# A change to a kernel

A Trainium2 kernel in raw Bass. Each change is traced through the code before it is run; then its result is given, and at the end why.

## The inputs

From the reference program:

~~~python
D_MODEL = 1024
BATCH = 1
SEQ = 512
DEPTH = 4
N_MIXERS = 3
SB_HEAD_DIM = 128
SB_HEADS = D_MODEL // SB_HEAD_DIM
DIFF_HALF_DIM = 128
DIFF_HEADS = D_MODEL // (2 * DIFF_HALF_DIM)
MEM_HEAD_DIM = 64
MEM_HEADS = 4
MEM_LEN = 256
MEM_WIDTH = MEM_HEADS * MEM_HEAD_DIM
MIX_WIDTH = D_MODEL
IN_WIDTH = 3 * MIX_WIDTH + MEM_WIDTH
OUT_IN_WIDTH = MIX_WIDTH + MEM_WIDTH
CONV_WIDTH = 3
D_FF = -(-8 * D_MODEL // (3 * 256)) * 256
BLOCK_Q = 128
N_DIFF = (DEPTH + 1) // 3
N_CONV = DEPTH // 3
NORM_EPS = 1e-6
HEAD_NORM_EPS = 1e-5
LAMBDA_STD = 0.1
DEPTH_2 = 1
D_A = D_MODEL
SGU_CHUNK = 128
SGU_GROUPS = 8
RWKV_HEAD = 64
D_B = D_MODEL
N_HEADS_B = D_B // RWKV_HEAD
LORA_W = _lora_dim(1.8, 0.5)
LORA_A = _lora_dim(1.8, 0.5)
LORA_G = _lora_dim(0.6, 0.8)
C_B = 3 * D_B + LORA_W + LORA_A + LORA_G
P_TOTAL = 2 * D_A + C_B + 2 * D_MODEL
D_FF_2 = 4 * D_MODEL
LN_EPS = 1e-5
GN_EPS = 64e-5
_first_inputs = second_inputs
_narrow_inputs = second_inputs
def setup_inputs(seed=0):
    out = dict(first_inputs(seed))
    for name, value in second_inputs(seed + 1).items():
        if name != "x":
            out[name + "_2"] = value
    return out
def setup_inputs(seed=0):
    import zlib
    import numpy as np
    out = dict(_drawn_inputs(seed))
    spreads = {}
    factors = {}
    for name, (base, spread) in spreads.items():
        noise = np.random.default_rng([zlib.crc32(name.encode()), seed]).standard_normal(out[name].shape)
        drawn = base * np.exp(spread * noise) if base else spread * noise
        out[name] = __import__('jax').numpy.asarray(drawn.astype(out[name].dtype))
    for name, factor in factors.items():
        out[name] = (out[name] * factor).astype(out[name].dtype)
    return out
~~~

## The kernel

This version passes the check below. Parts that the changes do not touch are left out, as marked.

~~~python
import math
from contextlib import ExitStack
import numpy as np
import concourse.bass as bass
from concourse import mybir
F32 = mybir.dt.float32
F32R = mybir.dt.float32r
ALU = mybir.AluOpType
ACT = mybir.ActivationFunctionType
AX = mybir.AxisListType
S_ = 512
D = 1024
KT = D // 128
# ... lines 14 to 53 left out
    def up(self, *keys, by=1):
        self.n += by
        for k in keys:
            self.value[k] = self.n
        return self.handle, by
# ... lines 59 to 63 left out
    def then_inc(self, sem, by):
        return self
# ... lines 66 to 72 left out
    def mm(self, out, l, r, start, stop, skip=False):
        return self.e.matmul(out, l, r, start=start, stop=stop, skip_group_check=skip) if self.e else Nothing()
# ... lines 75 to 125 left out
    def __init__(self, name, W, l, c0, ncols, parts, post, width=256, form="T", ntok=4, norm=None, bank=None, needs=(), gives=(), arg=None, lat=0.0,
                 later=(), dve=0.69):
        self.name, self.W, self.l, self.c0, self.ncols, self.post = name, W, l, c0, ncols, post
# ... lines 129 to 132 left out
        self.width, self.form, self.ntok, self.norm, self.bank, self.needs, self.gives, self.arg = (
            width, form, ntok, norm, bank, tuple(needs), tuple(gives), arg)
# ... lines 135 to 139 left out
        self.parts, self.wait, self.gap, self.hold = (act, dve, pool), wait, gap, hold
        self.group, self.last = group, last
def job_steps(job, grain=2):
    out = []
    for cg in range(job.c0, job.c0 + job.ncols, job.width):
        tiles = job.width // 128 if job.form == "T" else job.ntok
        cols = 0.120 * 3 if job.form == "N" else 0.227 * 3
        if job.form == "T" and job.norm == "mem":
            cols = 0.120 * 3
# ... lines 149 to 221 left out
def diff_steps(l, heads, u):
    out = []
    for h in heads:
# ... lines 225 to 229 left out
        def turn(q):
            return [Step("diff_probs", l, h, q, u, far=0.0, wait=0.0, dve=0.7 + 0.2 * (q + 1), needs=[("exp", l, h, q)], gives=[("probs", l, h, q)]),
                    Step("diff_turn", l, h, q, u, pe=0.11 * (q + 1), far=1.2, needs=[("probs", l, h, q)], gives=[("turned", l, h, q)])]
        out += scores(3) + scores(1) + turn(3) + scores(2) + turn(1) + scores(0) + turn(2) + turn(0)
        out += [Step("diff_values", l, h, u, pe=4.4, lat=3.3, needs=[("turned", l, h, 0)] + ([("mem", l)] if h >= 2 else []), gives=[("free", l, h)]),
# ... lines 235 to 246 left out
def out_jobs(l):
    W = ("w_o", l)
    if KINDS[l] == 2:
        return [Job(("out", l, 1), W, l, 0, D, [(8, 2, "mo", 8), (0, KT, "mix", 0)], "x", norm=2 * l + 1, needs=[("mem", l)],
# ... lines 251 to 253 left out
    return [Job(("out", l, 0), W, l, 0, D, [(0, n, "mix", 0), (8, 2, "mo", 8)], "add", norm=2 * l + 1, needs=some),
            Job(("out", l, 1), W, l, 0, D, [(n, 8 - n, "mix", n)], "x", width=256 if n == 4 else 512, norm=2 * l + 1,
                needs=[("head", l, h) for h in range(n, 8)])]
def qkv_jobs(l):
    W, jobs = ("w_in", l), []
    a = [(0, KT, "a", 0)]
    jobs.append(Job(("mq", l), W, l, 3 * D, 256, a, "mq", norm=2 * l, gives=[("mq", l)], bank=[2, 3]))
    for g in range(4):
# ... lines 262 to 266 left out
        jobs.append(Job(("q", l, g), W, l, 256 * g, 256, a, "q", norm=2 * l, needs=scored, arg=g))
        jobs.append(Job(("k", l, g), W, l, D + 256 * g, 256, a, "k", norm=2 * l, arg=g))
        jobs.append(Job(("v", l, g), W, l, 2 * D + 256 * g, 256, a, "v", form="N", norm=2 * l, needs=free, arg=g, gives=[("qkv", l, g)]))
    return jobs
def conv_jobs(l):
    W, jobs = ("w_in", l), []
    a = [(0, KT, "a", 0)]
    jobs.append(Job(("mq", l), W, l, 3 * D, 256, a, "mq", norm=2 * l, gives=[("mq", l)]))
    for g in range(4):
        jobs.append(Job(("cc", l, g), W, l, D + 256 * g, 256, a, "conv_c", norm=2 * l, arg=g))
        jobs.append(Job(("ch", l, g), W, l, 2 * D + 256 * g, 256, a, "conv_h", norm=2 * l, arg=g))
        jobs.append(Job(("cb", l, g), W, l, 256 * g, 256, a, "conv_b", norm=2 * l, arg=g, needs=[("mem", l)] if g >= 2 else [],
                        gives=[("head", l, 2 * g), ("head", l, 2 * g + 1)]))
    return jobs
def ffn_jobs(l, W1, W2, chunks, up0, gate, up, last, norm, after):
    jobs, c, end = [], 0, sum(chunks[-1])
    a = [(0, KT, "a", 0)]
    for f0, n in chunks:
# ... lines 285 to 296 left out
        if last == "last":
            jobs.append(Job(("down", l, f0), W2, l, 0, D, parts, last if done else "tokens", width=512, form="W", arg=f0))
# ... lines 299 to 301 left out
def pair_steps(p, u):
# ... lines 303 to 323 left out
    for n in range(1, 6):
        out += [vec("rw_level_a", n, pe=0.45, dve=0.84 if n < 5 else 0.0, needs=[("T", p, n - 1)] if n > 1 else []),
                vec("rw_level_z", n - 1, pe=0.45, lat=0.5, dve=0.69, gives=[("Z", p, n - 1)])]
        if n < 5:
            out += [vec("rw_level_b", n, pe=0.45, dve=0.7, needs=[("Z", p, n - 1)], gives=[("T", p, n)])]
    out += [Step("rw_init", p, u, pe=0.5), vec("rw_level_c", 5, pe=0.9, dve=0.7, needs=[("Z", p, 4)], gives=[("Z", p, 5)])]
    out += [vec("rw_solve", pe=1.05, dve=0.75, gap=0.2, hold=True, needs=[("Z", p, 5)]),
# ... lines 331 to 337 left out
def held_jobs():
    W, a = ("w_in_2", 0), [(0, KT, "a", 0)]
    return [Job("held_v", W, "s", D, D, a, "held_v", form="N", norm=9, arg=0),
            Job("held_u", W, "s", 0, D, a, "held", needs=[("end", 0)], norm=9, arg=8),
            Job("held_b", W, "s", C_GATE + D, D, a, "held", needs=[("end", 2)], norm=9, arg=16),
            Job("held_a", W, "s", C_GATE, D, a, "held", needs=[("end", 4)], norm=9, arg=24, gives=[("held",)])]
# ... lines 344 to 346 left out
def the_order():
# ... lines 348 to 351 left out
    for l in range(DEPTH):
        W = ("w_mem_kv", l)
        order_mem += job_steps(Job(("memk", l), W, l, 0, 256, [(0, KT, "mem", 0)], "memk", norm="mem", arg=l))
        order_mem += job_steps(Job(("memv", l), W, l, 256, 256, [(0, KT, "mem", 0)], "memv", form="N", ntok=2, norm="mem", arg=l))
        order_mem += [Step("mem_store", l)]
    load = [Step("begin", lat=17.0), Step("turn_rows", pe=0.35, lat=1.0, gives=["rows"])] + [Step("load_x", k, pe=0.45, lat=1.5) for k in range(KT + 1)]
    stage([0, 1, 2, 3], load, order_mem[:9] + [Step("mem_norm")] + order_mem[9:] + [Step("mem_lambda", needs=["rows"])])
# ... lines 359 to 411 left out
    order, plan, unit, bank = [], [], {}, {}
    for ring, steps in stages:
        turn, later = 0, []
        for s in steps:
# ... lines 416 to 423 left out
            if key not in unit:
                unit[key] = len(plan)
                k0, kc = job.parts[pi][:2]
                plan.append((job.W, k0, kc, cg, job.width))
# ... lines 428 to 435 left out
            order.append(("mm", job, cg, pi, mi, ka, kb, unit[key], bank[tile]))
            if pi == len(job.parts) - 1 and kb == job.parts[pi][1] and (job.form != "N" or mi % 2):
                later = [("evict", job, cg, tile[2], bank[tile])]
# ... lines 439 to 447 left out
FLAT = [(0, 0, 512), (1, 512, 512), (2, 1024, 256)]
class Semaphores:
    def __init__(self, new):
# ... lines 451 to 465 left out
        self.product, self.turned, self.meansq, self.attended = t("product"), t("turned"), t("meansq"), t("attended")
        self.rw_product = [t(f"rw_product{u}") for u in range(2)]
        self.weight_hi, self.norm_hi, self.square, self.rstd = t("weight_hi"), t("norm_hi"), t("square"), t("rstd")
        self.act_evict, self.act_attn, self.act_value, self.act_turn = t("act_evict"), t("act_attn"), t("act_value"), t("act_turn")
        self.rw_act = [t(f"rw_act{u}") for u in range(2)]
        self.weight_lo, self.norm_lo, self.evict, self.operand_lo = t("weight_lo"), t("norm_lo"), t("evict"), t("operand_lo")
# ... lines 472 to 477 left out
class Kernel:
    def __init__(self, d, m, P, sems, order, plan):
        self.d, self.m, self.P, self.S, self.order, self.plan = d, m, P, sems, order, plan
        self.c, self.v, self.st = m["c"], m["v"], m["st"]
        self.ident = m["c"][:, K_IDENT:K_IDENT + 128]
    def bank(self, b):
        return self.P[:, b, :]
# ... lines 485 to 502 left out
    def weights(self, u):
        W, k0, kc, c0, w = self.plan[u]
        s, n = u % NSLOT, kc * w
        return [self.m[x][s][:, 0:n].rearrange("p (k n) -> p k n", n=w) for x in ("hi", "lo")]
def put_row(e, K, sem, t, r, src, n=128):
    rows, k = K.m["rows"], src.shape[0] // n
    e.dma(rows[r:r + k, t, 0:n], src.rearrange("(r p) -> r p", p=n)).then_inc(*sem.up(0, by=16))
def tensor_program(e, K):
    m, P, S, c = K.m, K.P, K.S, K.c
    ident, bank = K.ident, K.bank
# ... lines 513 to 518 left out
    def load_mem():
        e.wait_ge(*S.ident_in.at(0))
        e.wait_ge(*S.gain_in.at(0))
        e.tp(P[:, 3, 0:8], m["gain"][0:8, :], ident[0:8, 0:8]).then_inc(*S.turned.up("gain"))
        freed[3] = (S.evict, "gain")
        e.wait_ge(*S.mem_in.at(0))
        for k in range(KT):
# ... lines 526 to 528 left out
            t.then_inc(*S.turned.up(("mem", k)))
            freed[k] = (S.norm_lo, ("mem", k))
    def turn_rows():
# ... lines 532 to 534 left out
        for i in range(3):
            t = e.tp(P[:, 6, 128 * i:128 * i + 128], m["rows"][:, i, :], ident)
        t.then_inc(*S.turned.up("rows"))
        freed[6] = (S.evict, "rows")
    def load_x(k):
        if k < KT:
# ... lines 541 to 546 left out
            t.then_inc(*S.turned.up(("x", k)))
            freed[b] = (S.evict, ("x", 0, k))
    def mm(job, cg, pi, mi, ka, kb, u, b):
        hi, lo = K.weights(u)
        k0, kc, src, a0 = job.parts[pi]
        H, L = K.operand(src)
        last_part = pi == len(job.parts) - 1
        if pi == 0 and ka == 0 and (job.form != "N" or mi % 2 == 0):
            take(b)
        e.wait_ge(*S.weight_lo.at(u))
        signals = []
        if kb == kc and mi == (job.width // 128 if job.form == "T" else job.ntok) - 1:
            signals.append(("unit", u))
        for k in range(ka, kb):
            if src == "a":
                e.wait_ge(*S.norm_lo.at((job.norm, k0 + k)))
            elif src == "mem":
                e.wait_ge(*S.norm_lo.at(("mem", k0 + k)))
            elif src == "mix" or src == "mo":
                e.wait_ge(*S.dve_value.at((job.l, k0 + k)))
            else:
                e.wait_ge(*S.operand_lo.at((src, job.l, k0 + k)))
            first, last = pi == 0 and k == 0, last_part and k == kc - 1
            if job.form == "T":
                n = H.shape[-1]
                o = bank(b)[:, 0:n]
                wh, wl = hi[:, k, 128 * mi:128 * mi + 128], lo[:, k, 128 * mi:128 * mi + 128]
                e.mm(o, wl, H[:, a0 + k, :], first, False)
                e.mm(o, wh, L[:, a0 + k, :], False, False)
                t = e.mm(o, wh, H[:, a0 + k, :], False, last)
            elif job.form == "W":
                o, ah, al = bank(b), H[:, a0 + k, 128 * mi:128 * mi + 128], L[:, a0 + k, 128 * mi:128 * mi + 128]
                e.mm(o, al, hi[:, k, :], first, False)
                e.mm(o, ah, lo[:, k, :], False, False)
                t = e.mm(o, ah, hi[:, k, :], False, last)
            else:
                o = bank(b)[:, 256 * (mi % 2):256 * (mi % 2) + 256]
                ah, al = H[:, a0 + k, 128 * mi:128 * mi + 128], L[:, a0 + k, 128 * mi:128 * mi + 128]
                e.mm(o, ah, lo[:, k, :], first and mi % 2 == 0, False, True)
                e.mm(o, al, hi[:, k, :], False, False, True)
                t = e.mm(o, ah, hi[:, k, :], False, last, True)
        if last_part and kb == kc and (job.form != "N" or mi % 2):
            tile = mi // 2 if job.form == "N" else mi
            signals.append((job.name, cg, tile))
            freed[b] = (S.act_evict if job.form == "N" else S.evict, (job.name, cg, tile))
        if signals:
            t.then_inc(*S.product.up(*signals))
# ... lines 594 to 607 left out
    def first_mean():
        token_means(9)
        e.wait_ge(*S.square_sum.at(("plain", KT - 1)))
        take(6)
        e.mm(bank(6), K.const(K_MEAN), m["plain"][:, :], True, True).then_inc(*S.meansq.up("plain"))
        freed[6] = (S.rstd, ("plain", "read"))
# ... lines 614 to 628 left out
    def mem_scores(l, n):
# ... lines 630 to 633 left out
        for q in range(2):
            tok = 256 * (n % 2) + 128 * q
            for h in range(2):
                rows = slice(64 * h, 64 * h + 64)
                t = e.mm(P[:, 5 + h, 256 * q:256 * q + 256], m["mq"][rows, ht, tok:tok + 128], km[rows, 256 * ht:256 * ht + 256],
# ... lines 639 to 674 left out
    def stick_turn(l, h, u):
        B, A = 2 + 3 * u, m["sA"][u]
# ... lines 677 to 684 left out
        t.then_inc(*S.attended.up(("turned", l, h)))
        for b in range(3):
            freed[B + b] = (S.act_attn, ("turned", l, h, b))
    def stick_values(l, h, u):
        B, A, g = 2 + 3 * u, m["sP"][u], h // 2
        e.wait_ge(*S.act_attn.at(("turned", l, h, 2)))
# ... lines 691 to 704 left out
    def diff_turn(l, h, q, u):
# ... lines 706 to 711 left out
        freed[b] = (S.act_attn, ("turned", l, h, q))
    def diff_values(l, h, u):
        B, par = 2 + 3 * u, h % 2
        e.wait_ge(*S.act_attn.at(("turned", l, h, 0)))
# ... lines 716 to 731 left out
    def rw_lora(p, u):
        lw, lx, done, B = m["rw"][u]["lw"], m["lx"], S.rw_product[u], 3 * u
# ... lines 734 to 737 left out
        e.mm(bank(B + 1), lw[0:64, 0, :], lx[0:64, 0, :], True, True).then_inc(*done.up((p, "lora_w")))
        e.mm(bank(B + 2), lw[64:128, 0, :], lx[64:128, 0, :], True, True).then_inc(*done.up((p, "lora_a")))
        take(B)
        e.mm(bank(B), lw[:, 1, :], lx[:, 1, :], True, False)
        e.wait_ge(*S.act_evict.at("lora rows"))
        e.wait_ge(*S.operand_lo.at("lora rows"))
        e.wait_ge(*S.rw_dve[u].at((p, "lora_lo")))
        e.mm(bank(B), m["lwX"][u][0:96, :], m["lxT"][0:96, :], False, True).then_inc(*done.up((p, "lora_g")))
        rw_free(u, 1, S.rw_act[u], (p, "lwd"))
        rw_free(u, 2, S.rw_act[u], (p, "aa"))
        rw_free(u, 0, S.rw_act[u], (p, "g"))
    def rw_square(p, u):
        e.wait_ge(*S.rw_act[u].at((p, "kk2")))
        take(3 * u)
        e.mm(bank(3 * u), K.const(K_BONES), m["rw"][u]["S0"], True, True).then_inc(*S.rw_product[u].up((p, "kk2")))
# ... lines 753 to 762 left out
    def rw_decay(p, u):
        e.wait_ge(*S.rw_dve[u].at((p, "rk")))
        take(3 * u + 1)
        e.mm(bank(3 * u + 1), K.const(K_BONES), m["rw"][u]["S2"], True, True).then_inc(*S.rw_product[u].up((p, "bonus")))
        rw_free(u, 1, S.rw_dve[u], (p, "bonus"))
    def rw_turn(p, u, n):
        A = m["rw"][u]
        e.wait_ge(*S.rw_dve[u].at((p, ("KR0", "nb", "kd")[n])))
        if n:
            j = (2, 0)[n - 1]
            take(3 * u + j)
            turn(3 * u + j, (A["aa"], A["S2"])[n - 1], (p, "turn", n), u)
            rw_free(u, j, S.rw_act[u], (p, "nat", n))
            return
        take(3 * u, 3 * u + 1)
        for q in range(4):
            for h in range(2):
                for x in range(2):
                    t = e.mm(P[half(h, x), 3 * u + h, 64 * q:64 * q + 64],
                             A["KR"][half(h, 0), 0, 128 * q + 64 * x:128 * q + 64 * x + 64], ident[half(h, 0), half(h, 0)],
                             True, True, True)
        t.then_inc(*S.rw_product[u].up((p, "turn", 0)))
        for j in range(2):
            rw_free(u, j, S.rw_act[u], (p, "nat", 0))
    def rw_gram(p, u, n):
        A, js = m["rw"][u], ((2, 1), (0, 2))[n]
        src = (A["aa"], A["S2"])[n]
# ... lines 790 to 792 left out
        for ck in range(8):
            for h in range(2):
                rows = slice(64 * h, 64 * h + 64)
                o = P[64 * (ck % 2):64 * (ck % 2) + 64, 3 * u + js[h], 128 * (ck // 2):128 * (ck // 2) + 128]
                t = e.mm(o, src[rows, 64 * ck:64 * ck + 64], A["KR"][rows, :, 64 * ck:64 * ck + 64], True, True, True)
# ... lines 798 to 800 left out
    def rw_first(p, u):
        A = m["rw"][u]
        take(3 * u, 3 * u + 1)
        for ck in range(8):
            for h in range(2):
                rows, x = slice(64 * h, 64 * h + 64), ck % 2
                o = P[64 * x:64 * x + 64, 3 * u + (h ^ x), 64 * (ck // 2):64 * (ck // 2) + 64]
                t = e.mm(o, A["KR"][rows, 0, 64 * ck:64 * ck + 64], A["aa"][rows, 64 * ck:64 * ck + 64], True, True, True)
# ... lines 809 to 811 left out
    def half(h, x):
        return slice(64 * (h ^ x), 64 * (h ^ x) + 64)
    def plain(a):
        return lambda h, q, s: a[64 * s:64 * s + 64, 256 * h + 64 * q:256 * h + 64 * q + 64]
    def paired(a):
        return lambda h, q, s: a[64 * s:64 * s + 64, 256 * (h ^ s) + 64 * q:256 * (h ^ s) + 64 * q + 64]
    def turned(a):
        return lambda h, q, s: a[64 * s:64 * s + 64, 128 * q + 64 * (h ^ s):128 * q + 64 * (h ^ s) + 64]
    def across(u, l, r, back, col=0):
        for q in range(4):
            for h in range(2):
                for x in range(2):
                    s, t = (h ^ x, x) if back else (x, h ^ x)
                    i = e.mm(P[64 * t:64 * t + 64, 3 * u + s, col + 64 * q:col + 64 * q + 64], l(h, q, s), r(h, q, s), True, True, True)
        return i
    def rw_level_a(p, u, n):
        A = m["rw"][u]
# ... lines 829 to 831 left out
        across(u, plain((A["cs"], A["S1"])[n % 2]), turned(A["k"]), False).then_inc(*S.rw_product[u].up((p, "U", n)))
        rw_free(u, 0, S.rw_act[u], (p, "U", n))
        rw_free(u, 1, S.rw_act[u], (p, "U", n))
    def rw_level_z(p, u, n):
        A = m["rw"][u]
        e.wait_ge(*S.rw_dve[u].at((p, "T", n)))
        take(3 * u + 2)
        for q in range(4):
            t = e.tp(P[:, 3 * u + 2, 128 * q:128 * q + 128], A["k"][:, 128 * q:128 * q + 128], ident)
        t.then_inc(*S.rw_product[u].up((p, "Z", n)))
        rw_free(u, 2, S.rw_dve[u], (p, "Z", n))
    def rw_level_b(p, u, n):
        A = m["rw"][u]
        e.wait_ge(*S.rw_act[u].at((p, "U", n)))
        e.wait_ge(*S.rw_dve[u].at((p, "Z", n - 1)))
        take(3 * u, 3 * u + 1)
        across(u, turned(A["kk"]), paired(A["S0"]), True).then_inc(*S.rw_product[u].up((p, "dT", n)))
        rw_free(u, 0, S.rw_dve[u], (p, "T", n))
        rw_free(u, 1, S.rw_dve[u], (p, "T", n))
    def rw_level_c(p, u, n):
        A = m["rw"][u]
        e.wait_ge(*S.rw_act[u].at((p, "U", n)))
        e.wait_ge(*S.rw_dve[u].at((p, "Z", n - 1)))
        take(3 * u + 2)
        for q in range(4):
            for h in range(2):
                for s in range(2):
                    t = e.mm(turned(P[:, 3 * u + 2, :])(h, q, s), paired(A["S0"])(h, q, s), turned(A["kk"])(h, q, s), True, True, True)
        t.then_inc(*S.rw_product[u].up((p, "dZ", n)))
        rw_free(u, 2, S.rw_dve[u], (p, "Z", n))
    def natural(u, n):
        return m["rw"][u]["nat"][:, n, :].rearrange("p (q f) -> p q f", f=128)
    def rw_init(p, u):
        A, vN = m["rw"][u], natural(u, 3)
# ... lines 866 to 885 stand in the diff
        A, nN, done = m["rw"][u], natural(u, 1), S.rw_product[u]
# ... lines 887 to 899 stand in the diff
    def rw_known(p, u):
        A, nN, dN, vN, done = m["rw"][u], natural(u, 1), natural(u, 2), natural(u, 3), S.rw_product[u]
        take(3 * u, 3 * u + 1)
        for q in range(4):
            for part in range(2):
                for x, h in TILES:
                    if 2 * q + x < 7:
                        rows, hr = slice(64 * x, 64 * x + 64), slice(64 * h, 64 * h + 64)
                        l, r = (nN[rows, q, hr], chunk_rows(A["cs"], h, q, x)) if part else (dN[rows, q, hr], vN[rows, q, hr])
                        t = e.mm(P[hr, 3 * u + x, 64 * q:64 * q + 64], l, r, part == 0, part == 1, True)
        for q in range(4):
            for part in range(2):
                for x, h in TILES:
                    rows, hr = slice(64 * x, 64 * x + 64), slice(64 * h, 64 * h + 64)
                    l = chunk_rows(A["cs"], h, q, x) if part else vN[rows, q, hr]
                    t = e.mm(P[hr, 3 * u + x, 256 + 64 * q:320 + 64 * q], l, A["LG"][rows, 1 - part, h, q, 64:128], part == 0, part == 1, True)
        t.then_inc(*done.up((p, "BQ")))
        rw_free(u, 0, S.rw_act[u], (p, "Q", 0))
        rw_free(u, 1, S.rw_act[u], (p, "Q", 1))
    def rw_chain(p, u, ck):
        A = m["rw"][u]
        hs, cs, before = [slice(64 * h, 64 * h + 64) for h in range(2)], slice(64 * ck, 64 * ck + 64), slice(64 * ck - 64, 64 * ck)
        if ck == 1:
            take(3 * u + 2)
        e.wait_ge(*S.rw_dve[u].at((p, "S", ck)))
        if ck < 7:
            for hr in hs:
                t = e.mm(P[hr, 3 * u + 2, 0:64], A["aa"][hr, cs], A["S1"][hr, before], True, True, True)
# ... lines 928 to 930 left out
        for hr in hs:
            t = e.mm(P[hr, 3 * u, cs], A["S1"][hr, before], A["KR"][hr, 1, cs], True, True, True)
# ... lines 933 to 941 left out
    def sgu_turn():
        e.wait_ge(*S.sgu_w_in.at(0))
        for b in range(2):
# ... lines 945 to 947 left out
            t.then_inc(*S.turned.up(("ws", b)))
# ... lines 949 to 964 left out
    def turn_x(k):
# ... lines 966 to 970 left out
        t.then_inc(*S.turned.up(("x by token", k)))
        freed[b] = (S.act_evict, ("x by token", k))
    todo = dict(load_mem=load_mem, turn_rows=turn_rows, load_x=load_x, norm=norm, first_mean=first_mean, mem_norm=mem_norm,
# ... lines 974 to 982 left out
def scalar_program(e, K):
    m, P, S, c, v, st = K.m, K.P, K.S, K.c, K.v, K.st
    bank = K.bank
# ... lines 986 to 994 left out
    def norm_tile(n, k):
# ... lines 996 to 1016 left out
        if n == 9:
            if k > 2:
                e.wait_ge(*S.square_sum.at(("plain", k - 2)))
            e.act(m["plain"][:, :] if k == 0 else m["psq"][:, k % 2, :], x, ACT.Square).then_inc(*S.square.up(("plain", k)))
    def load_mem():
        e.dma(m["gain"][0:8, :], K.d["g_mem"].rearrange("(k p) -> k p", p=128)).then_inc(*S.gain_in.up(0, by=16))
        e.wait_ge(*S.zeros.at("rows"))
# ... lines 1024 to 1035 left out
        for k in range(KT):
            o = P[:, k, 0:256]
            e.wait_ge(*S.turned.at(("mem", k)))
# ... lines 1039 to 1042 left out
    def load_x(k):
        if k < KT:
            e.wait_ge(*S.evict.at("rows"))
# ... lines 1046 to 1055 left out
    def first_mean():
        rsqrt((9, "tokens"), m["rc"][:, :], P[:, 5, 0:4], 5)
        rsqrt("plain", m["plain"][:, :], bank(6))
# ... lines 1059 to 1069 left out
    def evict(job, cg, tile, b):
# ... lines 1071 to 1121 left out
        elif post == "lora":
            k = job.arg + tile
            n = 32 if k == 2 else 128
            out = m["rw"][0]["S0"][0:n] if k == 2 else m["lx"][0:n, k, :]
            e.wait_ge(*S.evict.at(key))
            tmp = m["rw"][k % 2][("S1", "S1", "S2")[k]][0:n]
# ... lines 1128 to 1134 left out
            if k == 2:
                e.wait_ge(*S.act_evict.now())
                e.act(m["lxT"][0:32, :], out, ACT.Copy).then_inc(*S.act_evict.up("lora high"))
                e.act(m["lxT"][64:96, :], out, ACT.Copy).then_inc(*S.act_evict.up("lora rows"))
# ... lines 1139 to 1193 left out
    def stick_turn(l, h, u):
        e.wait_ge(*S.attended.at(("turned", l, h)))
        for b, o, w in FLAT:
            e.act(m["sP"][u][:, o:o + w], P[:, 2 + 3 * u + b, 0:w], ACT.Copy).then_inc(*S.act_attn.up(("turned", l, h, b)))
# ... lines 1198 to 1207 left out
    def diff_turn(l, h, q, u):
# ... lines 1209 to 1212 left out
        e.act(m["dT"][u][:, 0:q + 1, 128 * q:128 * q + 128], P[:, 4 + 3 * u, 0:w].rearrange("p (j n) -> p j n", n=128),
              ACT.Copy).then_inc(*S.act_attn.up(("turned", l, h, q)))
# ... lines 1215 to 1236 left out
    def lora_tail(p, u):
# ... lines 1238 to 1240 left out
        e.act(m["lwX"][u][0:96, :], m["rw"][u]["lw"][0:96, 2, :], ACT.Copy).then_inc(*S.rw_act[u].up((p, "lora_hi")))
    def rw_lora(p, u):
        A, done, mine = m["rw"][u], S.rw_product[u], S.rw_act[u]
        e.wait_ge(*done.at((p, "lora_w")))
        e.act(A["lwd"], bank(3 * u + 1), ACT.Sigmoid, 1.0, K.vec(1, p)).then_inc(*mine.up((p, "lwd")))
        e.wait_ge(*done.at((p, "lora_a")))
        e.act(A["aa"], bank(3 * u + 2), ACT.Sigmoid, 1.0, K.vec(2, p)).then_inc(*mine.up((p, "aa")))
        e.wait_ge(*done.at((p, "lora_g")))
        e.act(A["g"], bank(3 * u), ACT.Copy).then_inc(*mine.up((p, "g")))
    def rw_unit(p, u):
        A = m["rw"][u]
        e.wait_ge(*S.rw_dve[u].at((p, "kk")))
        if p == 0:
            e.wait_ge(*S.operand_lo.at("lora rows"))
        e.act(A["S0"], A["kk"], ACT.Square).then_inc(*S.rw_act[u].up((p, "kk2")))
    def rw_norm(p, u):
        A, mine = m["rw"][u], S.rw_act[u]
        e.wait_ge(*S.rw_dve[u].at((p, "kk_norm")))
        e.act(A["S1"], A["S1"], ACT.Ln, 2.0 ** 20, eps(3)).then_inc(*mine.up())
        e.wait_ge(*mine.now())
        e.act(A["S1"], A["S1"], ACT.Exp, -0.5, eps(4)).then_inc(*mine.up((p, "kk_inv")))
    def rw_bonus(p, u):
        A, mine = m["rw"][u], S.rw_act[u]
        e.wait_ge(*S.rw_dve[u].at((p, "before")))
        e.act(A["S0"], A["S0"], ACT.Exp).then_inc(*mine.up((p, "e0")))
        e.wait_ge(*S.rw_dve[u].at((p, "k")))
        e.act(A["S1"], A["cs"], ACT.Exp).then_inc(*mine.up((p, "e1")))
    def rw_decay(p, u):
        A, mine = m["rw"][u], S.rw_act[u]
        e.wait_ge(*S.rw_dve[u].at((p, "bonus")))
        e.act(A["S2"], A["cs"], ACT.Exp, -1.0).then_inc(*mine.up((p, "e2")))
    def rw_turn(p, u, n):
        e.wait_ge(*S.rw_product[u].at((p, "turn", n)))
        out = m["rw"][u]["nat"][:, n, :]
        if n:
            e.act(out, bank(3 * u + (2, 0)[n - 1]), ACT.Copy).then_inc(*S.rw_act[u].up((p, "nat", n)))
        else:
            e.act(two(out), P[:, 3 * u:3 * u + 2, 0:256], ACT.Copy).then_inc(*S.rw_act[u].up((p, "nat", n)))
    def two(x):
        return x.rearrange("p (b f) -> p b f", b=2)
    def rw_level_a(p, u, n):
        out = two(m["rw"][u]["S0"])
        e.wait_ge(*S.rw_product[u].at((p, "U", n)))
# ... lines 1284 to 1287 left out
        e.act(out, P[:, 3 * u:3 * u + 2, 0:256], ACT.Copy).then_inc(*S.rw_act[u].up((p, "U", n)))
    def rw_init(p, u):
        e.wait_ge(*S.rw_product[u].at((p, "U", 6)))
        e.act(two(m["rw"][u]["cs"]), P[:, 3 * u:3 * u + 2, 0:256], ACT.Copy).then_inc(*S.rw_act[u].up((p, "U", 6)))
    def rw_solve(p, u):
        A, mine = m["rw"][u], S.rw_act[u]
        e.wait_ge(*S.rw_product[u].at((p, "WU")))
        e.act(A["WU"][:, :, 256:512], two(bank(3 * u + 1)), ACT.Copy).then_inc(*mine.up((p, "WU", 1)))
    def rw_known(p, u):
        A, mine = m["rw"][u], S.rw_act[u]
# ... lines 1298 to 1302 left out
        A, mine = m["rw"][u], S.rw_act[u]
# ... lines 1304 to 1306 left out
        A, mine = m["rw"][u], S.rw_act[u]
# ... lines 1308 to 1346 left out
    def turn_x(k):
        e.wait_ge(*S.turned.at(("x by token", k)))
# ... lines 1349 to 1351 left out
    todo = dict(load_mem=load_mem, load_x=load_x, norm=norm, mem_norm=mem_norm, mem_lambda=mem_lambda, mem_scores=mem_scores, mem_turn=mem_turn,
# ... lines 1353 to 1361 left out
def vector_program(e, K):
    m, P, S, c, v, st = K.m, K.P, K.S, K.c, K.v, K.st
    bank = K.bank
# ... lines 1365 to 1378 left out
    def load_mem():
        e.wait_ge(*S.turned.at("gain"))
# ... lines 1381 to 1390 left out
    def turn_rows():
        e.wait_ge(*S.turned.at("rows"))
        e.cp(v[:, 0:88], P[:, 6, 0:88])
        e.cp(v[:, 96:384], P[:, 6, 96:384]).then_inc(*S.evict.up("rows"))
# ... lines 1395 to 1399 left out
    def load_x(k):
        if k < KT:
            e.wait_ge(*S.turned.at(("x", k)))
# ... lines 1403 to 1413 left out
    def evict(job, cg, tile, b):
# ... lines 1415 to 1509 left out
        elif post == "lora":
            k = job.arg + tile
            n = 32 if k == 2 else 128
            out, tmp = m["rw"][0]["S0"][0:n] if k == 2 else m["lx"][0:n, k, :], m["rw"][k % 2][("S1", "S1", "S2")[k]][0:n]
# ... lines 1514 to 1518 left out
        elif post == "shift":
            name, j, p, u = job.arg
            A = m["rw"][u]
            tmp = A["S1" if j == 1 else "S2"]
# ... lines 1523 to 1585 left out
        A, R_ = m["sA"][u], m["sP"][u]
# ... lines 1587 to 1627 left out
    def first_end(k):
        x = m["x"][:, k, :]
        e.wait_ge(*S.rstd.at("plain"))
        e.wait_ge(*S.evict.at(written[k]))
        e.stt(x, x, v[:, 96 + k:97 + k], m["plain"][:, :], ALU.mult, ALU.mult).then_inc(*S.evict.up(("first", k)))
    def lora_tail(p, u):
        if p == 0:
            e.wait_ge(*S.act_evict.at("lora high"))
            e.tt(m["lxT"][32:64, :], m["rw"][0]["S0"][0:32], m["lxT"][0:32, :].bitcast(F32), ALU.subtract).then_inc(*S.operand_lo.up("lora rows"))
        hi = m["lwX"][u][64:96, :]
        e.wait_ge(*S.rw_act[u].at((p, "lora_hi")))
        e.tt(hi, m["rw"][u]["lw"][64:96, 2, :], hi.bitcast(F32), ALU.subtract).then_inc(*S.rw_dve[u].up((p, "lora_lo")))
    def rw_lora(p, u):
        A, mine = m["rw"][u], S.rw_dve[u]
        e.wait_ge(*S.rw_act[u].at((p, "lwd")))
        e.ts(A["lwd"], A["lwd"], -math.exp(-0.5), None, ALU.mult).then_inc(*mine.up())
        e.wait_ge(*mine.now())
        e.wait_ge(*S.scan_in.at(0))
        e.scan(A["cs"], c[:, K_SCAN:K_SCAN + 512], A["lwd"]).then_inc(*mine.up((p, "cs")))
    def rw_unit(p, u):
        A, mine = m["rw"][u], S.rw_dve[u]
        e.wait_ge(*mine.at((p, "shifted", "k")))
        e.ts(A["kk"], A["k"], K.vec(3, p), None, ALU.mult).then_inc(*mine.up((p, "kk")))
    def rw_norm(p, u):
        A, mine = m["rw"][u], S.rw_dve[u]
        e.wait_ge(*S.rw_product[u].at((p, "kk2")))
        e.ts(A["S1"], bank(3 * u), 1e-24, None, ALU.max).then_inc(*mine.up((p, "kk_norm")))
    def rw_key(p, u):
        A, mine = m["rw"][u], S.rw_dve[u]
        e.wait_ge(*S.rw_act[u].at((p, "kk_inv")))
        e.tt(A["kk"], A["kk"], A["S1"], ALU.mult).then_inc(*mine.up((p, "unit")))
        e.wait_ge(*S.rw_act[u].at((p, "aa")))
        e.wait_ge(*mine.now())
        e.ts(A["S1"], A["aa"], 1.0, K.vec(4, p), ALU.subtract, ALU.mult).then_inc(*mine.up())
        e.wait_ge(*mine.now())
        e.stt(A["k"], A["S1"], 1.0, A["k"], ALU.add, ALU.mult).then_inc(*mine.up((p, "k")))
    def rw_bonus(p, u):
        A, mine = m["rw"][u], S.rw_dve[u]
        e.wait_ge(*mine.at((p, "shifted", "r")))
        e.wait_ge(*mine.at((p, "k")))
        e.stt(A["S2"], A["r"], K.vec(5, p), A["k"], ALU.mult, ALU.mult).then_inc(*mine.up((p, "rk")))
        e.wait_ge(*mine.at((p, "cs")))
        e.tt(A["S0"], A["cs"], A["lwd"], ALU.subtract).then_inc(*mine.up((p, "before")))
    def rw_centre(p, u):
        A, mine, v8 = m["rw"][u], S.rw_dve[u], q8(bank(3 * u + 2))
        e.wait_ge(*S.rw_product[u].at((p, "turn_v")))
        e.rsum(A["dc"], v8).then_inc(*mine.up())
        e.wait_ge(*mine.now())
        e.stt(q8(A["nat"][:, 3, :]), A["dc"].unsqueeze(2).to_broadcast([128, 8, 64]), -1.0 / 64, v8, ALU.mult, ALU.add
              ).then_inc(*mine.up((p, "nat3")))
    def rw_decay(p, u):
        A, mine = m["rw"][u], S.rw_dve[u]
# ... lines 1680 to 1682 left out
        e.tt(A["KR"][:, 0, :], A["kk"], A["S0"], ALU.mult).then_inc(*mine.up((p, "KR0")))
    def rw_scale(p, u, n):
        A, mine = m["rw"][u], S.rw_dve[u]
        chunks = A["S1"].rearrange("p (n t) -> p n t", t=64)
        if n:
            e.tt(A["S2"], A["k"], A["S2"], ALU.mult).then_inc(*mine.up((p, "kd")))
            return
        e.wait_ge(*S.rw_act[u].at((p, "e1")))
        e.tt(A["KR"][:, 1, :], A["r"], A["S1"], ALU.mult)
        e.cp(A["dc"], chunks[:, :, 63])
        e.stt(A["aa"], A["kk"], -1.0, A["aa"], ALU.mult, ALU.mult).then_inc(*mine.up())
        e.wait_ge(*mine.now())
        e.wait_ge(*S.rw_act[u].at((p, "e2")))
        e.tt(A["aa"], A["aa"], A["S2"], ALU.mult).then_inc(*mine.up((p, "nb")))
    def rw_gram(p, u, n):
        mask = c[:, K_LH:K_LH + 128].unsqueeze(1).to_broadcast([128, 4, 128])
        e.wait_ge(*S.rw_product[u].at((p, "gram", n)))
        for h in range(2):
            e.tt(m["rw"][u]["LG"][:, n, h], bank(3 * u + ((2, 1), (0, 2))[n][h]).rearrange("p (q f) -> p q f", f=128), mask,
# ... lines 1702 to 1710 left out
    def level_mask(u, out, n):
        mask = c[:, K_LEV + 64 * n:K_LEV + 64 * n + 64].unsqueeze(1).to_broadcast([128, 4, 64])
        for h in range(2):
            t = e.tt(half(out, h), m["rw"][u]["LG"][:, 0, h, :, 0:64], mask, ALU.mult)
        return t
    def rw_first(p, u):
        A, mine = m["rw"][u], S.rw_dve[u]
# ... lines 1718 to 1723 left out
        level_mask(u, A["S1"], 1).then_inc(*mine.up((p, "X", 1)))
    def rw_level_z(p, u, n):
        e.wait_ge(*S.rw_product[u].at((p, "Z", n)))
        e.cp(m["rw"][u]["kk"], bank(3 * u + 2)).then_inc(*S.rw_dve[u].up((p, "Z", n)))
    def rw_level_a(p, u, n):
        A = m["rw"][u]
        if n < 5:
            if n == 1:
                e.wait_ge(*S.rw_act[u].at((p, "e2")))
            else:
                e.wait_ge(*S.rw_product[u].at((p, "U", n - 1)))
            level_mask(u, (A["cs"], A["S1"])[(n + 1) % 2], n + 1).then_inc(*S.rw_dve[u].up((p, "X", n + 1)))
# ... lines 1736 to 1739 left out
    def rw_level_c(p, u, n):
        Z = m["rw"][u]["kk"]
        e.wait_ge(*S.rw_product[u].at((p, "dZ", n)))
        e.tt(Z, Z, bank(3 * u + 2), ALU.add).then_inc(*S.rw_dve[u].up((p, "Z", n)))
    def by_parity(x):
        return x.rearrange("p (q x f) -> p x q f", x=2, f=64)
    def rw_solve(p, u):
        A, mine = m["rw"][u], S.rw_dve[u]
        e.wait_ge(*S.rw_product[u].at((p, "WU")))
        e.cp(A["WU"][:, :, 0:256], bank(3 * u).rearrange("p (a f) -> p a f", a=2)).then_inc(*mine.up((p, "WU", 0)))
    def rw_transfer(p, u):
        A, mine = m["rw"][u], S.rw_dve[u]
        KR1 = by_parity(A["KR"][:, 1, :])
        e.wait_ge(*S.rw_product[u].at((p, "MN")))
        for x in range(2):
            e.tt(by_parity(A["aa"])[:, x, 1 - x:4 - x, :], q8(P[:, 3 * u + x, 0:256])[:, 1 - x:4 - x, :], eye(3), ALU.add)
            t = e.tt(KR1[:, x], KR1[:, x], q8(P[:, 3 * u + x, 256:512]), ALU.add)
        t.then_inc(*mine.up((p, "N")))
    def rw_known(p, u):
        A, mine = m["rw"][u], S.rw_dve[u]
        e.wait_ge(*S.rw_product[u].at((p, "BQ")))
        for x in range(2):
            decay = A["dc"].rearrange("p (q x) -> p x q", x=2)[:, x, 0:4 - x].unsqueeze(2).to_broadcast([128, 4 - x, 64])
            e.tt(by_parity(A["S1"])[:, x, 0:4 - x, :], q8(P[:, 3 * u + x, 0:256])[:, 0:4 - x, :], decay, ALU.mult
                 ).then_inc(*mine.up((p, "B", x), *[(p, "S", 1)] * x))
    def rw_chain(p, u, ck):
        A, S_ = m["rw"][u], m["rw"][u]["S1"][:, 64 * ck:64 * ck + 64]
# ... lines 1767 to 1771 left out
        e.stt(S_, P[:, 3 * u + 2, 0:64], A["dc"][:, ck:ck + 1], S_, ALU.mult, ALU.add).then_inc(*S.rw_dve[u].up((p, "S", ck + 1)))
    def rw_out(p, u):
        A, mine = m["rw"][u], S.rw_dve[u]
# ... lines 1775 to 1779 left out
        A, mine = m["rw"][u], S.rw_dve[u]
# ... lines 1781 to 1793 left out
    def sgu_turn():
        up = c[:, K_UP:K_UP + 128].unsqueeze(1).to_broadcast([128, 4, 128])
        for b in range(2):
            e.wait_ge(*S.turned.at(("ws", b)))
# ... lines 1798 to 1840 left out
    todo = dict(load_mem=load_mem, turn_rows=turn_rows, load_x=load_x, mem_lambda=mem_lambda, mem_scores=mem_scores, mem_probs=mem_probs,
# ... lines 1842 to 1850 left out
def pool_program(e, K):
    m, S = K.m, K.S
# ... lines 1853 to 1858 left out
    def load_mem():
        e.memset(m["rows"][:, :, :], 0.0).then_inc(*S.zeros.up("rows"))
# ... lines 1861 to 1865 left out
    def evict(job, cg, tile, b):
# ... lines 1867 to 1876 left out
        elif post == "x" and mt:
            square_sum(job.norm, mt, m["acc"][:, :], (m["sq"][:, :], m["scr"][:, 3, :])[mt % 2])
            if job.norm == 9:
                square_sum("plain", mt, m["plain"][:, :], m["psq"][:, mt % 2, :])
# ... lines 1881 to 1896 left out
    def stick_mask(l, h, u, n):
        b, cols = FLAT[n][0], ((384,), (768, 896), (1152,))[n]
        for name, A, fill in (("rest", m["sP"][u], 1.0), ("sigma", m["sA"][u], 0.0)):
            e.wait_ge(*S.act_attn.at((name, l, h, b)))
            for k in cols:
                t = e.below(A[:, k:k + 128], fill)
            t.then_inc(*S.diagonal.up((name, l, h, b)))
    todo = dict(load_mem=load_mem, load_x=load_x, evict=evict, diff_values=diff_values, stick_mask=stick_mask)
# ... lines 1905 to 1907 left out
def sync_program(e, K):
    m, d, S = K.m, K.d, K.S
    def fetch(u):
        if u < len(K.plan):
            W, k0, kc, c0, w = K.plan[u]
# ... lines 1913 to 1915 left out
            e.dma(m["raw"][s][:, 0:n].rearrange("p (k n) -> p k n", n=w),
                  d[W[0]][W[1], k0 * 128:(k0 + kc) * 128, c0:c0 + w].rearrange("(k p) n -> p k n", p=128)
# ... lines 1918 to 1921 left out
    def load_mem():
# ... lines 1923 to 1931 left out
        e.wait_ge(*S.zeros.at("rows"))
# ... lines 1933 to 1965 left out
    def rw_begin(p, u):
        lw, here = m["rw"][u]["lw"], slice(128 * p, 128 * p + 128)
        if p >= 2:
            e.wait_ge(*S.rw_product[u].at((p - 2, "lora_g")))
        else:
            e.wait_ge(*S.meansq.at("plain"))
        e.dma(lw[0:64, 0, :], d["w_lora_w_2"][0, :, here]).then_inc(*S.lora_in[u].up(by=16))
        e.dma(lw[64:128, 0, :], d["a_lora_w_2"][0, :, here]).then_inc(*S.lora_in[u].up(by=16))
        e.dma(lw[:, 1, :], d["g_lora_w_2"][0, 0:128, here]).then_inc(*S.lora_in[u].up(by=16))
        for r in range(3):
            e.dma(lw[32 * r:32 * r + 32, 2, :], d["g_lora_w_2"][0, 128:160, here]).then_inc(*S.lora_in[u].up(p, by=16))
# ... lines 1977 to 2044 left out
    todo = dict(load_mem=load_mem, mem_store=mem_store, mem_first=mem_first, mem_values=mem_values, first_store=first_store,
# ... lines 2046 to 2050 left out
def memory_map(nc):
    pos = [(int(nc.sbuf_base) + 63) // 64 * 64]
    m = {}
    def at(name, shape, dt=F32, off=None):
# ... lines 2055 to 2058 left out
        m[name] = nc.alloc_sbuf_tensor_at(name, [128] + list(shape), dt, offset=o)
# ... lines 2060 to 2085 left out
    at("rows", [3, 128], off=big + 32768)
# ... lines 2087 to 2094 left out
    at("q", [4, S_], off=big + 32768)
    at("k", [4, S_], off=big + 40960)
    at("vn", [2, 4, 256], off=big + 49152)
    at("mq", [2, S_], off=big + 57344)
    m["sA"] = [nc.alloc_sbuf_tensor_at(f"sA{u}", [128, 1280], F32, offset=ex + 5120 * u) for u in range(2)]
    m["sP"] = [nc.alloc_sbuf_tensor_at(f"sP{u}", [128, 1280], F32, offset=acc + 5120 * u) for u in range(2)]
    at("ds0", [2, S_], off=acc)
    at("dT0", [4, S_], off=acc + 4096)
    at("ds1", [2, S_], off=big + 61440)
    at("dT1", [4, S_], off=ex)
    m["ds"], m["dT"] = [m["ds0"], m["ds1"]], [m["dT0"], m["dT1"]]
    at("dx0", [2, 256], off=cc + 4 * K_SCAN)
    at("dx1", [2, 256], off=ex + 8192)
    m["dx"] = [m["dx0"], m["dx1"]]
    at("plain", [S_], off=big + 16384)
    at("psq", [2, S_], off=big + 16384 + 4096)
    at("squares", [5, S_], off=ex)
    m["squares"] = [None, m["sq"][:, :], m["scr"][:, 3, :]] + [m["squares"][:, j, :] for j in range(5)]
    at("cc", [2, S_], off=big + 32768)
    at("cu", [2, S_ + 8], off=big + 32768 + 4096)
    at("cy", [2, S_], off=big + 32768 + 8320)
    at("o", [KT, S_], off=m0)
    regions = [[big, 65536], [acc, 12288], [kv, 4096], [aH + 16384, 4096], [aL + 16384, 4096], [ex, exn]]
    def place(n, sh, dt=F32):
        size = (4 * int(np.prod(sh)) + 63) // 64 * 64
        r = next(r for r in regions if r[1] >= size)
        at(n, sh, dt, off=r[0])
        r[0] += size
# ... lines 2123 to 2137 stand in the diff
    m["lwX"] = []
    for u in range(2):
        at(f"lwX{u}", [128], F32R, off=ex + 10240 + 512 * u)
        m["lwX"].append(m[f"lwX{u}"])
    at("mixed", [KT, S_], off=big + 16384)
    at("vg", [4, D], off=bL + 16384)
    at("wsn", [8, 128], off=ex)
    at("wsT", [8, 128], off=ex + 4096)
    at("sb", [D], off=aH + 16384)
    at("bs", [4, 12], off=acc + 2048)
    at("hold0", [S_], off=cc + 4 * K_DIST)
    assert regions[-1][0] <= ex + 8192
    at("hold1", [S_], off=ex + 8192)
    m["hold"] = [m["hold0"][:, :], m["hold1"][:, :]]
    for q, off in enumerate((ex, ex + 4096, aH + 16384, aL + 16384)):
        at(f"xt{q}", [D], off=off)
    m["xt"] = [m[f"xt{q}"] for q in range(4)]
    at("gain_by_token", [D], off=kv)
    return m
def second_order_program(nc, d):
    m = memory_map(nc)
    order, plan = the_order()
    with ExitStack() as ctx:
        psum = ctx.enter_context(nc.psum_tensor("P", [128, 8, 512], F32))
        S = Semaphores(lambda name: ctx.enter_context(nc.semaphore(name)))
        K = Kernel(d, m, psum, S, order, plan)
        for program in (sync_program, tensor_program, scalar_program, vector_program, pool_program):
            program(Engine(None), K)
# ... lines 2166 to 2206 left out
~~~

## The check

Each version is built for the chip and then run in the instruction-level simulator with its race detector on. The run must end, and the outputs must be finite and agree with the reference within bounds. A version can fail by a data race, a semaphore race, a deadlock, NaN or inf, wrong values, a read of memory that it has not written, or a refusal by the build. The simulator fills memory that was never written with NaN and refuses most reads of bytes that still belong to an earlier tile.

## Change 1, to the kernel above

~~~diff
--- before.py
+++ after.py
@@ -866,20 +866,34 @@
         e.wait_ge(*S.rw_act[u].at((p, "nat", 2)))
         e.wait_ge(*S.rw_dve[u].at((p, "nat3")))
         take(3 * u, 3 * u + 1)
-        across(u, lambda h, q, s: A["LG"][64 * s:64 * s + 64, 1, h, q, 0:64],
-               lambda h, q, s: vN[64 * s:64 * s + 64, q, 64 * h:64 * h + 64], False).then_inc(*S.rw_product[u].up((p, "U", 6)))
+        for q in range(4):
+            for h in range(2):
+                for x in range(2):
+                    rows = slice(64 * x, 64 * x + 64)
+                    t = e.mm(P[64 * (h ^ x):64 * (h ^ x) + 64, 3 * u + h, 64 * q:64 * q + 64], A["LG"][rows, 1, h, q, 0:64],
+                             vN[rows, q, 64 * h:64 * h + 64], True, True, True)
+        t.then_inc(*S.rw_product[u].up((p, "U", 6)))
         rw_free(u, 0, S.rw_act[u], (p, "U", 6))
         rw_free(u, 1, S.rw_act[u], (p, "U", 6))
     def rw_solve(p, u):
-        A, kN, Z = m["rw"][u], plain(m["rw"][u]["nat"][:, 0, :]), turned(m["rw"][u]["kk"])
+        A, Z = m["rw"][u], turned(m["rw"][u]["kk"])
         e.wait_ge(*S.rw_dve[u].at((p, "Z", 5)))
         e.wait_ge(*S.rw_act[u].at((p, "U", 6)))
         take(3 * u, 3 * u + 1)
-        across(u, Z, kN, True)
-        across(u, Z, paired(A["cs"]), True, 256).then_inc(*S.rw_product[u].up((p, "WU")))
+        for q in range(4):
+            for h in range(2):
+                for x in range(2):
+                    s, cols = h ^ x, slice(256 * h + 64 * q, 256 * h + 64 * q + 64)
+                    t = e.mm(two(bank(3 * u + s))[64 * x:64 * x + 64, :, 64 * q:64 * q + 64], Z(h, q, s),
+                             beside(A["nat"][64 * s:64 * s + 64, 0, cols], A["cs"][64 * s:64 * s + 64, cols]), True, True, True)
+        t.then_inc(*S.rw_product[u].up((p, "WU")))
         rw_free(u, 0, S.rw_dve[u], (p, "WU", 0))
         rw_free(u, 1, S.rw_act[u], (p, "WU", 1))
     TILES = ((0, 0), (1, 1), (0, 1), (1, 0))
+    def two(x):
+        return x.rearrange("p (a f) -> p a f", a=2)
+    def beside(a, b):
+        return bass.AP(a.tensor, a.offset, [list(a.ap[0]), [b.offset - a.offset, 2], list(a.ap[1])])
     def chunk_rows(a, h, q, x):
         return a[64 * x:64 * x + 64, 256 * (h ^ x) + 64 * q:256 * (h ^ x) + 64 * q + 64]
     def rw_transfer(p, u):
@@ -887,13 +901,12 @@
         take(3 * u, 3 * u + 1)
         for q in range(4):
             for x, h in TILES:
+                rows, hr, cols = slice(64 * x, 64 * x + 64), slice(64 * h, 64 * h + 64), slice(64 * q, 64 * q + 64)
+                o, W, n = two(bank(3 * u + x))[hr, :, cols], chunk_rows(A["lwd"], h, q, x), A["LG"][rows, 0, h, q, 64:128]
                 if 0 < 2 * q + x < 7:
-                    t = e.mm(P[64 * h:64 * h + 64, 3 * u + x, 64 * q:64 * q + 64], chunk_rows(A["lwd"], h, q, x),
-                             nN[64 * x:64 * x + 64, q, 64 * h:64 * h + 64], True, True, True)
-        for q in range(4):
-            for x, h in TILES:
-                t = e.mm(P[64 * h:64 * h + 64, 3 * u + x, 256 + 64 * q:320 + 64 * q], chunk_rows(A["lwd"], h, q, x),
-                         A["LG"][64 * x:64 * x + 64, 0, h, q, 64:128], True, True, True)
+                    t = e.mm(o, W, beside(nN[rows, q, hr], n), True, True, True)
+                else:
+                    t = e.mm(o[:, 1, :], W, n, True, True, True)
         t.then_inc(*done.up((p, "MN")))
         rw_free(u, 0, S.rw_dve[u], (p, "N"))
         rw_free(u, 1, S.rw_dve[u], (p, "N"))
@@ -2123,15 +2136,15 @@
         r[1] -= size
         return m[n][:, :] if len(sh) == 1 else m[n]
     for u in range(2):
-        place(f"LG{u}", [2, 2, 4, 128])
-        place(f"nat{u}", [4, S_])
+        place(f"rw_rows{u}", [10, S_])
     place("lx", [2, S_])
     place("lxT", [S_], F32R)
     m["rw"] = []
     for u in range(2):
-        rw = {n: m[f"{n}{u}"] for n in ("LG", "nat")}
-        for n, sh in (("KR", [2, S_]), ("r", [S_]), ("k", [S_]), ("v", [S_]), ("WU", [2, S_]), ("aa", [S_]), ("kk", [S_]),
-                      ("g", [S_]), ("S0", [S_]), ("S1", [S_]), ("S2", [S_]), ("lw", [3, 128]), ("dc", [8])):
+        rows, (nat, LG, WU) = m[f"rw_rows{u}"], ((2, 6, 0), (0, 4, 8))[u]
+        rw = dict(nat=rows[:, nat:nat + 4, :], LG=rows[:, LG:LG + 4, :].rearrange("p (n h) (q f) -> p n h q f", h=2, f=128), WU=rows[:, WU:WU + 2, :])
+        for n, sh in (("S0", [S_]), ("S1", [S_]), ("S2", [S_]), ("r", [S_]), ("k", [S_]), ("v", [S_]), ("aa", [S_]), ("kk", [S_]),
+                      ("g", [S_]), ("KR", [2, S_]), ("lw", [3, 128]), ("dc", [8])):
             rw[n] = place(f"rw_{n}{u}", sh)
         rw["lwd"], rw["cs"] = rw["WU"][:, 0, :], rw["WU"][:, 1, :]
         m["rw"].append(rw)
~~~

### Trace

1. Inventory of the diff, in order.
   - `rw_init`: `across(..., False)` becomes an explicit loop. It touches banks 3u and 3u+1, LG row n=1 and nat slot 3.
   - `rw_solve`: two `across` passes become one matmul per (q, h, x) with a two-block moving operand and a two-block output. New helpers are `two` and `beside`.
   - `rw_transfer`: the N and M passes merge, and tiles 0 and 7 keep only the second block.
   - `memory_map`: LG, nat and WU of each u become views of one `rw_rows{u}` of [10, 512], and the placement order of the rest changes.
   - No semaphore key or wait is added or removed.

2. Does the new `rw_init` still put each product where its reader looks?
   - The old `across` with back False used s=x, t=h^x, so it wrote bank 3u+x, half h^x. The scalar engine copies bank b to `cs` columns 256b. Head h at half t was therefore at 256(h^t), the layout `paired` reads.
   - The new line writes bank 3u+h, half h^x, so head h at half t sits at 256h.
   - The new reader takes `A["cs"][64*s:64*s+64, cols]` with cols starting at 256h+64q and s=h^x.
   - Trip h=0, x=1, q=2: written to bank 3u, partitions 64-127, columns 128:192. It is copied to cs[64:128, 128:192] and read with s=1, cols 128:192. Trip h=1, x=1, q=3: bank 3u+1, half 0, columns 192:256 go to cs[0:64, 448:512], read with s=0, cols 448:512.
   - The writer and the reader changed together, and the values agree.

3. Does the new bank choice collide between row tiles?
   - In `rw_init` the operands sit on rows 64x while the bank is 3u+h, so bank 3u receives row tile 0 into half 0 and row tile 1 into half 1. Bank 3u+1 receives row tile 0 into half 1 and row tile 1 into half 0.
   - The Trainium skill's PSUM page quotes the vendor saying row tiles may not share a bank at once, and measures the error for one bank × quadrant. Here every quadrant of each bank has only one row tile.
   - The printed `rw_first` has the same pattern: bank 3u+(h^x), half x, rows 64h. The measured condition is not met, though the vendor's wider wording leaves a small doubt.
   - In `rw_solve` both operands start at 64s and the bank is 3u+s. In `rw_transfer` the rows are 64x and the bank is 3u+x. Those keep one row tile per bank.

4. Are the values of `rw_solve` preserved?
   - Old outputs were bank 3u+s, half x, columns 64q for nat0 and 256+64q for cs. `two(bank)[64x.., :, 64q:64q+64]` names exactly those two blocks, 256 apart, 128 columns in one bank.
   - `Z(h, q, s)` is unchanged, and the nat block is `plain` as before.
   - Each matmul has start True and stop True. Its clearing of bits in other columns harms nothing, because no group stays open.

5. Is `beside` a legal operand?
   - Both inputs start on the same partition, so `b.offset - a.offset` has no partition part.
   - Solve, u=0: nat row 2, cs = WU row 1, giving step −512. Solve, u=1: nat row 0, cs row 9, giving +4608.
   - Transfer, u=0, q=0: nN is row 3 column 64h and n is row 6+h column 64, step 3·512+512h+64−64h, positive. For u=1 the rows are 1 and 4+h, with the same distance.
   - All steps fit a signed 16-bit field, and both blocks stay inside the partition's 5120-element row. Dim 0 keeps `list(a.ap[0])`, one full row. Whether the builder takes a negative outer step is not printed. The skill's Fast Weight Load range includes negative steps, which favours legality.
   - The four slices each have exactly two dims, so `a.ap[1]` is [1, 64]. Stationary, moving and output shapes agree: 64 rows, 2×64.

6. `rw_transfer` trips.
   - q=0, x=0: 2q+x=0, so only `o[:, 1, :]` is written with n. q=0, x=1: both blocks. q=3, x=1: value 7, again only block 1. This is the old guard.
   - The vector engine reads `q8(P[..., 0:256])[:, 1-x:4-x, :]`: for x=0 it takes q 1..3, for x=1 q 0..2. All are written, and block 1 is written for all q.
   - The last q=3 matmul carries the MN increment, after every earlier one in order. The matmuls complete in program order, so it covers them.

7. Views.
   - LG as four rows (n h), each (q f) with f=128, gives offset (2n+h)·512+128q+f, identical to [2, 2, 4, 128]. WU [2, 512] and nat [4, 512] keep their shapes.
   - Rows for u=0: WU 0-1, nat 2-5, LG 6-9. For u=1: nat 0-3, LG 4-7, WU 8-9. They are disjoint.
   - `bass` is imported, and `two` and `beside` are bound before any step runs.

8. Does the placement fit?
   - big: 2·20480 + 4096 + 2048 = 47104. Nine arrays of 2048 for u=0 bring it to 65536, exactly full.
   - acc: KR0 4096, lw0 1536, dc0 64, then S0, S1, S2 of u=1 6144, total 11840 of 12288; dc1 takes 64 more.
   - kv holds r1 and k1, aH's tail v1 and aa1, aL's tail kk1 and g1. ex gets KR1 4096 and lw1 1536, so it ends at ex+5632 and the assert at ex+8192 holds. The old layout also ended there.

9. Do moved buffers meet older tenants?
   - `plain` at big+16384 is now under rows0 row 8, LG0 with n=1, h=0. Its writer `rw_gram` is on the vector engine, behind the gram products. `first_end`, a reader of `plain`, is on that queue too, and its reads are likely covered by the wait for `(p, "kd")` ahead of the gram products. The different order for u=0 keeps WU0 at big+0, away from `plain`. That matters because ACT writes `lwd` early.
   - `psq` at big+20480 lies under nat1, written after the first pair's turn, long past `square_sum`.
   - lx moves to big+40960, and rw0 S0/S1/S2 to big+47104. Their first writer is the lora evict, behind products waiting for every norm 9 tile, hence behind all matmuls that read the FFN data in big.
   - rw1 S1 goes from ex to acc+7744, with the same first writer.

10. The DMA into lw0 is less comfortable.
    - `rw_begin` for p<2 waits only for `S.meansq.at("plain")`. lw0 moved from acc+0 to acc+4096; lw1 stays at ex+4096.
    - Whether something at acc+4096 is still read after that mean depends on the map and `norm_tile`, both left out. The plain mean does wait for the last square sum, so most uses are past.

11. The late loads carry a similar doubt.
    - `sb` (aH tail) now lands on v1 and aa1 instead of aa1 and kk1. `gain_by_token` lands on r1 and k1 instead of WU1. `wsn` lands on KR1, and `bs` at acc+2048 on KR0.
    - Their waits are in left-out lines. `mixed` overlaps LG0 with n=1 as well as u=1 data; its job should follow the rw outputs.

12. Weighing.
    - The arithmetic, layouts, flags and bank use are all consistent, and the row orders look chosen around `plain`.
    - The riskiest new access is the moving read through `beside` with step −512, closed by `WU=rows[:, WU:WU+2, :]` sharing a tensor with nat.
    - A data race from the relocated lw0 or the late loads is the main alternative, possible but not shown by any printed line. The forecast is a pass.

Verdict before the run: it passes the check (chance of passing: 66 in 100).

### Result

The version passed the check. It also gave the right result on a Trainium2 chip.

## Why change 1 passed

A near version failed with a data race:

~~~text
RaceCondition: Single-core race (core 0)
WRITE(rw_S10_120) without proper synchronization with prior op READ(acc_72) which is PE instruction #11518, but this WRITE is only synchronized with PE instructions through #11517.
Prior Instruction I-14404 :  PE Matmult out=[dt.float32@P_set+2560:[[4096, 128], [1, 1]]] in=[dt.float32@c_66_set+256:[[2310, 128], [1, 1]], dt.float32@acc_72_set:[[512, 128], [1, 128]]] start_tensor_calc=True stop_tensor_calc=True tile_size=(128, 128) tile_position=(0, 0) 
[cut]
~~~

From that version to this one:

~~~diff
--- before.py
+++ after.py
@@ -886,5 +886,5 @@
                     s, cols = h ^ x, slice(256 * h + 64 * q, 256 * h + 64 * q + 64)
                     t = e.mm(two(bank(3 * u + s))[64 * x:64 * x + 64, :, 64 * q:64 * q + 64], Z(h, q, s),
-                             A["rows"][64 * s:64 * s + 64, 0:10:9, cols], True, True, True)
+                             beside(A["nat"][64 * s:64 * s + 64, 0, cols], A["cs"][64 * s:64 * s + 64, cols]), True, True, True)
         t.then_inc(*S.rw_product[u].up((p, "WU")))
         rw_free(u, 0, S.rw_dve[u], (p, "WU", 0))
@@ -2137,13 +2137,13 @@
         return m[n][:, :] if len(sh) == 1 else m[n]
     for u in range(2):
-        place(f"rows{u}", [10, S_])
+        place(f"rw_rows{u}", [10, S_])
     place("lx", [2, S_])
     place("lxT", [S_], F32R)
     m["rw"] = []
     for u in range(2):
-        rows = m[f"rows{u}"]
-        rw = dict(rows=rows, nat=rows[:, 0:4, :], LG=rows[:, 4:8, :].rearrange("p (n h) (q f) -> p n h q f", h=2, f=128), WU=rows[:, 8:10, :])
-        for n, sh in (("KR", [2, S_]), ("r", [S_]), ("k", [S_]), ("v", [S_]), ("aa", [S_]), ("kk", [S_]),
-                      ("g", [S_]), ("S0", [S_]), ("S1", [S_]), ("S2", [S_]), ("lw", [3, 128]), ("dc", [8])):
+        rows, (nat, LG, WU) = m[f"rw_rows{u}"], ((2, 6, 0), (0, 4, 8))[u]
+        rw = dict(nat=rows[:, nat:nat + 4, :], LG=rows[:, LG:LG + 4, :].rearrange("p (n h) (q f) -> p n h q f", h=2, f=128), WU=rows[:, WU:WU + 2, :])
+        for n, sh in (("S0", [S_]), ("S1", [S_]), ("S2", [S_]), ("r", [S_]), ("k", [S_]), ("v", [S_]), ("aa", [S_]), ("kk", [S_]),
+                      ("g", [S_]), ("KR", [2, S_]), ("lw", [3, 128]), ("dc", [8])):
             rw[n] = place(f"rw_{n}{u}", sh)
         rw["lwd"], rw["cs"] = rw["WU"][:, 0, :], rw["WU"][:, 1, :]
~~~

The easiest place to break was placement. Joining WU to LG and nat for both u fills 40960 bytes of `big`; with `lx` and `lxT` that makes 47104, leaving 18432. The near version placed KR (4096), six 2048-byte arrays and S0 there, filling it, so S1 of u=0 fell at acc+0, on `acc`. Its message names exactly that: `rw_S10` written without synchronization with PE instruction #11518, which reads `acc_72`, the write being synchronized only through #11517. The read, into the start of bank 5 with a one-column constant, is likely a `token_means(9)` matmul. The write is likely the lora evict's `tmp`.

The passing line starts its list `("S0", [S_]), ("S1", [S_]), ("S2", [S_])`, so u=0's three lie at big+47104 to big+53248. KR0 takes acc+0 instead. Its writer `rw_decay` follows `rw_norm` on the vector queue, which waits on `rw_product` `(p, "kk2")`, a matmul that by all signs is issued after `first_mean`; the lines that order the steps are left out.

The rule, from the message: the writer's wait must cover the last PE read of those bytes. The tensor engine page's in-order matmul completion makes the later wait sufficient. In the kernel before the change, S1 of u=0 sat at big+61440.

The rows 0:10:9 slice names the same bytes as `beside` would there; the message does not blame it.

The trace in hindsight. The forecast was right. Steps 2, 4, 5 and 6 carry the layout and operand argument, and step 8's sums hold when recounted. The gap is in steps 8 and 9: KR0's place in `acc` is counted, but KR0 is never tested against the `acc` tensor that PE reads late, which is where the near version failed. Step 9 treats the lora evict as late enough for `big`; if the near version's write is indeed the lora evict's, the near run shows it is not late enough for `acc`. The result settles, for the simulator, the negative step of −512, the lw0 load and the late loads; the chip's right result supports the operand form and bank use. Steps 10 and 11 rested on left-out lines.

To carry over. When a change enlarges or reorders entries in a first-fit memory map, recompute every buffer's new address, and for each that lands on an older tensor check that its first writer's wait covers that tensor's last uses on every engine, here a read on PE.
